# Two transformer layers with attention, convolution, feed-forward and mixture of experts

A Trainium2 kernel in raw Bass, and a series of changes to it. Each change is traced through the code, then its result is given.

The sync engine streams weight tiles into two `raw` buffers; the scalar engine makes `w_hi`, the vector engine makes `w_lo` by subtraction, and the tensor engine multiplies them into two alternating halves of `psT`. Activations and scratch data share `pool`, whose 256-column chunks are reused from phase to phase. During the "ffn" groups gpsimd loads ada tiles, the scalar engine scales them in place, gpsimd adds them into `ADACC`, the tensor engine reduces that into `psP`, and the vector engine copies the sums into `mod`. Norms square on the scalar engine, sum on the tensor engine and finish on the vector engine. Every order between engines comes from explicit semaphores with running counts, such as `used`, `lo_done`, `emptied`, `sums_part` and `ada_used`.

## The inputs

The reference program's inputs, by name, type and shape:

~~~text
x: float32 [1, 256, 2048]
mem: float32 [1, 256, 2048]
mix_norm_g: float32 [1, 2048]
mem_norm_g: float32 [1, 2048]
w_in: float32 [1, 2048, 12288]
gate_b: float32 [1, 6144]
conv_w: float32 [1, 31, 1024]
conv_b: float32 [1, 1024]
conv_ln_g: float32 [1, 1024]
conv_ln_b: float32 [1, 1024]
w_conv_out: float32 [1, 1024, 2048]
rel_bias: float32 [1, 16, 513]
w_attn_out: float32 [1, 1024, 2048]
w_mem_kv: float32 [1, 2048, 2048]
w_mem_out: float32 [1, 1024, 2048]
w_o: float32 [1, 2048, 2048]
ffn_norm_g: float32 [1, 2048]
w_up: float32 [1, 2048, 11264]
ffn_conv_w: float32 [1, 3, 11264]
ffn_conv_b: float32 [1, 11264]
w_down: float32 [1, 5632, 2048]
final_norm_g: float32 [2048]
c_2: float32 [1, 2048]
rel_bias_2: float32 [32, 32]
router_w_2: float32 [2048, 16]
router_bias_2: float32 [16]
norm1_g_2: float32 [1, 2048]
norm2_g_2: float32 [1, 2048]
ada_w_2: float32 [1, 2048, 12288]
ada_b_2: float32 [1, 12288]
w_in_2: float32 [1, 2048, 5144]
nsa_pe_k_2: float32 [1, 32, 64]
nsa_pe_v_2: float32 [1, 32, 64]
nsa_cmp_w1_k_2: float32 [1, 2048, 128]
nsa_cmp_w2_k_2: float32 [1, 128, 64]
nsa_cmp_w1_v_2: float32 [1, 2048, 128]
nsa_cmp_w2_v_2: float32 [1, 128, 64]
sinks_2: float32 [1, 8]
mix_norm_g_2: float32 [1, 4, 512]
w_out_2: float32 [1, 2048, 2048]
exp_w_gate_2: float32 [1, 16, 2048, 512]
exp_w_up_2: float32 [1, 16, 2048, 512]
exp_w_down_2: float32 [1, 16, 512, 2048]
final_g_2: float32 [2048]
~~~

## The kernel

This version passes the check below. Parts that the changes do not touch are left out, as marked.

~~~python
from contextlib import ExitStack, contextmanager
import numpy as np
import concourse.bass as bass
from concourse import mybir
F32 = mybir.dt.float32
F32R = mybir.dt.float32r
U32 = mybir.dt.uint32
ALU = mybir.AluOpType
ACT = mybir.ActivationFunctionType
AX = mybir.AxisListType
P = 128
S = 256
D = 2048
DC = D // P
HALF = D // 2
HC = HALF // P
TAPS = 31
PAD = TAPS - 1
DFF = 5632
FC = DFF // P
G1 = FC // 4
NE = 16
EPS = 1e-6
NEG = -1e30
NCMP = (S - 32) // 16 + 1
RAW = 2
SPL = 4
AHEAD = SPL - 1
POOLC = 75
PHASES = [("km", HC, "A"), ("vm", HC, "A"), ("qm", HC, "A"), ("q", HC, "A"), ("k", HC, "A"),
# ... lines 31 to 42 left out
OWN = owners()
NT = len(OWN)
BASE = {}
# ... lines 46 to 49 left out
PARAMS = [("mem_norm_g", 16), ("mix_norm_g", 16), ("ffn_norm_g", 16), ("final_norm_g", 16),
# ... lines 51 to 53 left out
PCOL = {}
# ... lines 55 to 58 left out
NPAR = _at
class Tile:
    def __init__(self, k, i=None, n=0, body=None):
        self.k, self.i, self.n, self.body = k, i, n, k if body is None else body
    def __add__(self, m):
        return Tile(self.k + m, self.i, self.n, self.body)
    def plus(self, value, slope):
        return value if self.i is None else value + slope * self.i
    def count(self):
        return self.plus(self.k + 1, self.n)
    def emptied(self, who):
        if self.i is None:
            return OWN[:max(self.k + 1, 0)].count(who)
        each = OWN[self.body:self.body + self.n].count(who)
        if each == 0:
            return OWN[:self.k + 1 + self.n].count(who)
        return OWN[:self.k + 1 + self.n].count(who) - each + each * self.i
class Tally:
    def __init__(self, sem):
        self.sem, self.n, self.i, self.per = sem, 0, None, 0
    def value(self):
        return self.n if self.i is None else self.n + self.per * self.i
    def add(self, ins):
        ins.then_inc(self.sem, 1)
        self.n += 1
        return self.value()
    @contextmanager
    def loop(self, i, per, rounds):
        self.i, self.per, began = i, per, self.n
        yield
        assert self.n - began == per, (self.n - began, per)
        self.i, self.n = None, began + per * rounds
def wait(eng, sem, value):
    if not isinstance(value, int) or value > 0:
        eng.wait_ge(sem, value)
KV_ORDER = [0, 4, 1, 5, 2, 6, 3, 7]
MEM_UNITS = [dict(kind="mem", q=2 * h, k=2 * h, v=2 * h) for h in range(4)]
LOCAL_UNITS = [dict(kind="local", q=h // 2, half=h % 2, k=h // 2, v=h // 2, head=h) for h in range(16)]
# ... lines 97 to 112 left out
SECOND_UNITS = second_units()
ALL_UNITS = MEM_UNITS + LOCAL_UNITS + SECOND_UNITS
def bias_dmas(unit):
    return {"mem": 0, "cmp": 0, "local": 4}.get(unit["kind"], 2)
def bias_total(u):
    return sum(bias_dmas(x) for x in ALL_UNITS[u % 2:u + 1:2])
NORMS = [("mem", 16), ("x", 16), ("lnmean", 8), ("lnvar", 8), ("ffn", 16), ("final", 16),
         ("norm1", 16), ("mixa", 4), ("mixb", 4), ("mixc", 4), ("mixd", 4), ("norm2", 16), ("final2", 16)]
NORM_AT = {n: k for k, (n, _) in enumerate(NORMS)}
# ... lines 122 to 129 left out
SPLITS = [("mem", 16), ("x", 16), ("oa", 8), ("om", 8), ("cv", 8), ("merged", 16), ("ffn", 16),
          ("norm1", 16), ("mixa", 4), ("mixb", 4), ("mixc", 4), ("mixd", 4), ("norm2", 16)]
SPLIT_AT, _at = {}, 0
for _name, _n in SPLITS:
    SPLIT_AT[_name] = (_at, _n)
    _at += _n
def split_end(name):
    return sum(SPLIT_AT[name])
ADA_STEPS = {step: j for j, step in enumerate([0, 2, 3, 5, 6, 8, 9, 11])}
def build(nc, tiles, ada_tiles, x_d, mem_d, params_d, rel_rev, onehot_d, maskrow_d, ident_d,
          cmpmask_d, tab_d, sinks_d, rbias_d, router_d, gd_d, w1_d, w2_d, pe_d, grp_d, out, fbias_d, comb_d):
    with ExitStack() as ctx:
        def sb(name, shape, dt=F32):
            return ctx.enter_context(nc.sbuf_tensor(name, shape, dt))
        def ps(name, shape):
            return ctx.enter_context(nc.psum_tensor(name, shape, F32))
        def sem(name):
            return ctx.enter_context(nc.semaphore(name))
# ... lines 148 to 172 left out
        hi_done, lo_done, used = sem("tile_hi_done"), sem("tile_lo_done"), sem("tile_multiplied")
        emptied = {"A": sem("sums_emptied_act"), "D": sem("sums_emptied_dve")}
        L = {n: sem(f"loaded_{n}") for n in
             ("par", "mem", "x", "x_again", "ident", "tables", "sinks", "w1", "cmp", "gd", "router", "comb")}
        names = ["ones_set", "squares_ready", "sums_part", "variance_ready", "std_ready", "normed_ready",
                 "act_hi_ready", "act_lo_ready", "scores_ready", "max_ready", "exp_ready", "recip_ready",
                 "probs_ready", "probs_transposed", "probs_copied", "pv_ready", "head_out", "centered",
                 "conv_in", "conv_done", "dve_step", "merged_ready", "taps_done",
                 "silu_done", "pairs_read", "hidden_hi", "hidden_lo", "ada_used", "ada_added", "ada_scaled", "ada_summed",
                 "ada_sums", "ada_copied", "bias_rows", "bias_rows_copied",
                 "bias_rows_stored", "gd_hi", "gd_lo", "gd_sums", "gd_ready", "cmp_in", "cmp_hidden",
                 "cmp_gelu", "cmp_tanh", "cmp_out", "cmp_ready", "cv_silu", "router_hi",
                 "router_lo", "router_sums", "affinity", "combine", "combine_tr", "combine_copied",
                 "combine_stored", "y_ready", "output_stored", "final_ready", "masks_set", "c_act",
                 "first_out", "mean_sums", "cmp_sums", "cmp_out_used"]
        W = {n: sem(n) for n in names}
        bias_landed = [sem(f"bias_landed{i}") for i in range(2)]
        ada_landed = [sem(f"ada_landed{i}") for i in range(2)]
        def pc(name, j=None, n=1):
            at, width = PCOL[name]
            if j is None:
                return par[:, at:at + width]
            return par[:, at + j:at + j + n] if isinstance(j, int) else par[:, bass.ds(j + at, n)]
        def chunks(a, n):
            return pool[:, a:a + n, :]
        def flat(a, n):
            return pool[:, a:a + n, :].rearrange("p c s -> p (c s)")
        X, MEMX, KM, VM = 0, 16, 32, 40
        QM, Q, CV = 48, 56, 64
        K, V = 16, 24
        SQ = 64
        SQLN = 48
        GLU = 44
        B0, B1, B2 = 0, 16, 32
        H = 32
        ADA, ADACC = 0, 16
        US, YS, HF = 20, 25, 48
        PRE = 0
        Q2, K2, V2, W1, KP = 0, 16, 48, 64, 30
        SC1, SC2 = (0, 8, 12), (60, 28, 68)
        Y, COMB, ES = 0, 16, 52
        GDRAW, RRAW = 60, 60
# ... lines 215 to 217 left out
        def one(name, src, c):
            return cv[:, c, :] if name in ("cv", "lnvar") else pool[:, src + c, :]
        us = flat(US, 5)[:, 0:4 * (S + 2)].rearrange("p (c s) -> p c s", c=4)
        _cols = [0]
        def col(n):
            _cols[0] += n
            return small[:, _cols[0] - n:_cols[0]]
# ... lines 225 to 236 left out
        c_x, c_u, c_g = col(2 * NCMP), col(2 * NCMP), col(2 * NCMP)
        def gate_col(part, qt, j):
            return gd[:, 24 * qt + j:24 * qt + j + 1]
        block = ctx.enter_context(nc.Block())
        @block.sync
        def _(sp):
            def load_tile(t):
                wait(sp, lo_done, (t + -RAW).count())
                sp.dma_start(raw[:, t.k % RAW, :], tiles[t.k if t.i is None else t.i * t.n + t.k])\
                    .then_inc(landed[t.k % RAW], 16)
            def toeplitz(dst, dram, base, rows, cols, slot):
                sp.dma_start(dst, bass.AP(dram.tensor, base, [[dram.shape[2] - 1, rows], [1, cols]]))\
                    .then_inc(bias_landed[slot], 16)
            def load_bias(units, u, at, scratch):
# ... lines 251 to 260 left out
                else:
                    base = unit["row"] * P * 512 + 255
                    toeplitz(b0[:, 0:P], fbias_d, base, P, P, slot)
                    toeplitz(b1[:, :], fbias_d, base - P, P, S, slot)
            def load_tiles(first, end):
                with sp.Fori(0, (end - first) // 4) as i:
                    for k in range(4):
                        load_tile(Tile(first + k, i, 4))
# ... lines 269 to 285 left out
        def _(act):
            def split(t):
                if t.i is None and t.k >= NT:
                    return
                wait(act, used, (t + -SPL).count())
                act.wait_ge(landed[t.k % RAW], t.plus(16 * (t.k // RAW + 1), 16 * (t.n // RAW)))
                nc.scalar.activation(w_hi[:, t.k % SPL, :], raw[:, t.k % RAW, :], ACT.Copy).then_inc(hi_done, 1)
            def sums(t, n=S):
                act.wait_ge(used, t.count())
                return psT[:, t.k % 2, 0:n]
            def linear(name, n, dest, scale):
                peeled = 4 if name == "km" else 0
                for k in range(peeled):
                    split(Tile(k + AHEAD))
                    nc.scalar.activation(pool[:, dest + k, :], sums(Tile(k)), ACT.Copy, scale=scale)\
                        .then_inc(emptied["A"], 1)
                with act.Fori(0, (n - peeled) // 4) as i:
                    for k in range(4):
                        t = Tile(BASE[name] + peeled + k, i, 4)
                        split(t + AHEAD)
                        nc.scalar.activation(pool[:, bass.ds(i * 4 + (dest + peeled + k), 1), :], sums(t), ACT.Copy,
                                             scale=scale).then_inc(emptied["A"], 1)
            def others(name, n):
                with act.Fori(0, n // 4) as i:
                    for k in range(4):
                        split(Tile(BASE[name] + k, i, 4) + AHEAD)
            def norm(name, src, sq=SQ):
                n = dict(NORMS)[name]
                for g in range(n // 4):
                    at = SQ_AT[name] + g
                    wait(act, W["sums_part"], at - 1)
                    nc.scalar.activation(chunks(sq + 4 * (at % 2), 4), (cv[:, 4 * g:4 * g + 4, :] if name == "lnvar" else chunks(src + 4 * g, 4)),
                                         ACT.Square).then_inc(W["squares_ready"], 1)
                act.wait_ge(W["variance_ready"], NORM_AT[name] + 1)
                nc.scalar.activation(var[:, :], var[:, :], ACT.Sqrt).then_inc(W["std_ready"], 1)
            def hi(name, src, dst, bias=None, pre=None):
                for c in range(SPLIT_AT[name][1]):
                    if pre:
                        act.wait_ge(W["normed_ready"], PRE_AT[pre] + c + 1)
                    nc.scalar.activation(a_hi[:, dst + c, :], one(name, src, c), ACT.Identity,
                                         bias=zero if bias is None else bias[:, c:c + 1])\
                        .then_inc(W["act_hi_ready"], 1)
# ... lines 328 to 389 left out
            with act.Fori(0, 4) as i:
                for k in range(12):
                    t = Tile(BASE["gates"] + k, i, 12)
                    split(t + AHEAD)
                    nc.scalar.activation(pool[:, bass.ds(12 * i + k, 1), :], sums(t), ACT.Sigmoid,
                                         bias=pc("gate_b", 12 * i + k)).then_inc(emptied["A"], 1)
            hi("oa", Q, 8)
            hi("om", QM, 0)
# ... lines 398 to 401 left out
            for c in range(HC):
                act.wait_ge(W["normed_ready"], PRE_AT["lnvar"] + c + 1)
                nc.scalar.activation(cv[:, c, :], cv[:, c, :], ACT.Silu,
                                     bias=pc("ln_b", c)).then_inc(W["cv_silu"], 1)
            act.wait_ge(W["cv_silu"], HC)
            act.wait_ge(used, BASE["ym"])
# ... lines 408 to 412 left out
            others("wo", DC)
            act.wait_ge(emptied["D"], OWN[:BASE["ffn"]].count("D"))
            norm("ffn", H)
            act.wait_ge(used, BASE["ffn"])
            hi("ffn", PRE, 0, pre="ffn")
            def ada_scale(j, g):
                act.wait_ge(ada_landed[j % 2], 64 * g + 16 * (j // 2 + 1))
                for r in range(2):
                    part = flat(ADA + 8 * (j % 2) + 4 * r, 4)
                    ins = nc.scalar.activation(part, part, ACT.Copy, scale=cact[:, 2 * j + r:2 * j + r + 1])
                ins.then_inc(W["ada_scaled"], 1)
            def ffn_up(t, g, half, row):
                for k in range(4):
                    split(t + k + AHEAD)
                    f = 8 * g + (4 * half + k)
                    if k % 2 == 0:
                        act.wait_ge(W["pairs_read"], 4 * g + (2 * half + k // 2 + 1))
                    src = sums(t + k)
                    nc.scalar.activation(us[:, k, 2:2 + S], src, ACT.Copy)
                    nc.scalar.activation(pool[:, YS + k, :], src, ACT.Identity, scale=row("fconv_w", 2 * 88 + f),
                                         bias=row("fconv_b", f)).then_inc(emptied["A"], 1)
                    if k % 2:
                        act.wait_ge(W["taps_done"], 8 * g + (4 * half + k + 1))
                        nc.scalar.activation(pool[:, YS + k, :], pool[:, YS + k, :], ACT.Silu)\
                            .then_inc(W["silu_done"], 1)
                    if isinstance(g, int):
                        ada_scale(4 * half + k, 0)
                    elif 8 * half + k in ADA_STEPS:
                        ada_scale(ADA_STEPS[8 * half + k], g)
            def expert_up(t, g, half, row):
                for k in range(4):
                    split(t + k + AHEAD)
                    if k % 2 == 0:
                        act.wait_ge(W["pairs_read"], 4 * g + (4 * G1 + 2 * half + k // 2 + 1))
                    nc.scalar.activation(pool[:, ES + k, :], sums(t + k), ACT.Copy if k % 2 else ACT.Silu)\
                        .then_inc(emptied["A"], 1)
            def hidden_hi(t, g, before):
                act.wait_ge(W["pairs_read"], 4 * g + (4 * before + 6))
                act.wait_ge(used, t.count())
                nc.scalar.activation(h_hi[:, :, :], chunks(HF, 4), ACT.Copy).then_inc(W["hidden_hi"], 1)
            def groups(name, up, n, before, ada):
                b = BASE[name]
                for half in range(2):
                    up(Tile(b + 4 * half), 0, half, pc)
                hidden_hi(Tile(b + 7), 0, before)
                with act.Fori(0, n - 1) as i:
                    t = Tile(b + 8, i, 12)
                    up(t, i + 1, 0, pc)
                    for k in range(4):
                        split(t + 4 + k + AHEAD)
                        if ada and 4 + k in ADA_STEPS:
                            ada_scale(ADA_STEPS[4 + k], i + 1)
                    up(t + 8, i + 1, 1, pc)
                    hidden_hi(t + 11, i + 1, before)
                for k in range(4):
                    split(Tile(b + 12 * n - 4 + k) + AHEAD)
                    if ada:
                        ada_scale(2 * k, n)
                        ada_scale(2 * k + 1, n)
            act.wait_ge(L["par"], 16)
            nc.scalar.activation(cact[:, :], pc("c"), ACT.Silu).then_inc(W["c_act"], 1)
            act.wait_ge(W["c_act"], 1)
            groups("ffn", ffn_up, G1, 0, True)
            act.wait_ge(emptied["D"], OWN[:BASE["q2"]].count("D"))
            norm("final", H)
            act.wait_ge(W["normed_ready"], PRE_AT["norm1"])
            norm("norm1", H)
            act.wait_ge(used, BASE["q2"])
            hi("norm1", PRE, 0, bias=mod[:, 0:16], pre="norm1")
            linear("q2", 16, Q2, 1.0 / 8)
            linear("k2", 12, K2, 1.0)
            linear("v2", 8, V2, 1.0)
            act.wait_ge(L["gd"], 16)
# ... lines 486 to 512 left out
            act.wait_ge(W["combine_tr"], 1)
            nc.scalar.activation(pool[0:NE, RRAW + 2, :], psP[0:NE, 0:S], ACT.Copy).then_inc(W["combine_copied"], 1)
            groups("moe", expert_up, NE, G1, False)
            act.wait_ge(W["first_out"], DC)
            norm("final2", H)
        @block.tensor
        def _(pe):
            def begin(t):
                pe.wait_ge(lo_done, t.count())
                for who in "AD":
                    wait(pe, emptied[who], (t + -2).emptied(who))
# ... lines 524 to 529 left out
            def feature_major(t):
                begin(t)
                for k in range(DC):
                    last = three(psT[:, t.k % 2, 0:S], t, a_hi[:, k, :], a_lo[:, k, :], k, k == 0, k == DC - 1)
                last.then_inc(used, 1)
# ... lines 535 to 553 left out
            def down(t):
                begin(t)
                for n in range(4):
                    for k in range(4):
                        last = three(psT[:, t.k % 2, n * S:n * S + S], t, h_hi[:, k, :], h_lo[:, k, :],
                                     4 * n + k, k == 0, k == 3)
                last.then_inc(used, 1)
            def tiles_of(name, n, multiply, *args):
                peeled = 4 if name in ("km", "ya") else 0
                for k in range(peeled):
                    multiply(Tile(BASE[name] + k), *args)
                with pe.Fori(0, (n - peeled) // 4) as i:
                    for k in range(4):
                        multiply(Tile(BASE[name] + peeled + k, i, 4), *args)
            def norm(name, sq=SQ):
                n = dict(NORMS)[name]
                wait(pe, W["variance_ready"], NORM_AT[name])
                for g in range(n // 4):
                    at = SQ_AT[name] + g
                    pe.wait_ge(W["squares_ready"], at + 1)
                    for c in range(4):
                        last = nc.tensor.matmul(psN, ones[:, :], pool[:, sq + 4 * (at % 2) + c, :],
                                                start=g == 0 and c == 0, stop=g == n // 4 - 1 and c == 3)
                    last.then_inc(W["sums_part"], 1)
            def outs_before(units, u):
                return sum(x.get("part") in (None, 2) for x in units[:u])
# ... lines 580 to 661 left out
            for c in range(HC):
                last = nc.tensor.matmul(psN, ones[:, :], cv[:, c, :], start=c == 0, stop=c == HC - 1)
            last.then_inc(W["mean_sums"], 1)
            norm("lnvar", SQLN)
            pe.wait_ge(W["act_lo_ready"], split_end("oa"))
            tiles_of("ya", HC, half_width, 8)
            pe.wait_ge(W["act_lo_ready"], split_end("om"))
            tiles_of("ym", HC, half_width, 0)
            pe.wait_ge(W["act_lo_ready"], split_end("cv"))
            tiles_of("yc", HC, half_width, 8)
            pe.wait_ge(W["act_lo_ready"], split_end("merged"))
            tiles_of("wo", DC, feature_major)
            norm("ffn")
            pe.wait_ge(W["act_lo_ready"], split_end("ffn"))
            def ada_reduce(g):
                pe.wait_ge(W["ada_used"], 8 * g + 8)
                for m in range(8):
                    last = nc.tensor.matmul(psP[:, m:m + 1], flat(ADACC, 4)[:, m * P:m * P + P], ones[:, 0:1],
                                            start=True, stop=True)
                last.then_inc(W["ada_sums"], 1)
            def groups(name, n, before, ada):
                b = BASE[name]
                for k in range(8):
                    feature_major(Tile(b + k))
                with pe.Fori(0, n - 1) as i:
                    t = Tile(b + 8, i, 12)
                    for k in range(4):
                        feature_major(t + k)
                        if ada and k == 0:
                            ada_reduce(i)
                    pe.wait_ge(W["hidden_lo"], i + (before + 1))
                    for k in range(4):
                        down(t + 4 + k)
                    for k in range(4):
                        feature_major(t + 8 + k)
                if ada:
                    ada_reduce(n - 1)
                pe.wait_ge(W["hidden_lo"], before + n)
                for k in range(4):
                    down(Tile(b + 12 * n - 4 + k))
            groups("ffn", G1, 0, True)
            norm("final")
            ada_reduce(G1)
            pe.wait_ge(L["tables"], 48)
            pe.wait_ge(W["ada_copied"], G1 + 1)
            nc.tensor.matmul(psP[0:32, :], flat(Q2, 1)[0:32, 0:32], flat(Q2 + 1, 2)[0:32, :], start=True, stop=True)\
                .then_inc(W["bias_rows"], 1)
            norm("norm1")
            pe.wait_ge(W["act_lo_ready"], split_end("norm1"))
            tiles_of("q2", 16, feature_major)
            tiles_of("k2", 12, feature_major)
            tiles_of("v2", 8, token_major)
            feature_major(Tile(BASE["mixed2"]))
            for k in range(1, 4):
# ... lines 716 to 719 left out
            def narrow(n):
                for tt in range(2):
                    for k in range(DC):
                        xh, xl = a_hi[:, k, tt * P:tt * P + P], a_lo[:, k, tt * P:tt * P + P]
                        dst = psO[:, tt * n:tt * n + n]
                        nc.tensor.matmul(dst, xh, hh[:, k * n:k * n + n], start=k == 0, stop=False)
                        nc.tensor.matmul(dst, xh, hl[:, k * n:k * n + n], start=False, stop=False)
                        last = nc.tensor.matmul(dst, xl, hh[:, k * n:k * n + n], start=False, stop=k == DC - 1)
                return last
            pe.wait_ge(W["variance_ready"], NORM_AT["norm1"] + 1)
            narrow(24).then_inc(W["gd_sums"], 1)
            for r in range(2):
                pe.wait_ge(W["cmp_in"], r + 1)
                wait(pe, W["cmp_sums"], r)
                for part in range(2):
                    pe.wait_ge(L["w1"], 32 * (2 * r + part + 1))
                    for j in range(2):
                        for i in range(16):
# ... lines 738 to 756 left out
            for m in range(4):
                if m == 0:
                    pe.wait_ge(W["head_out"], 52)
                norm("mix" + "abcd"[m])
            pe.wait_ge(W["act_lo_ready"], split_end("mixd"))
            tiles_of("wout", DC, feature_major)
            norm("norm2")
            pe.wait_ge(W["act_lo_ready"], split_end("norm2"))
            pe.wait_ge(W["router_lo"], 1)
            pe.wait_ge(W["variance_ready"], NORM_AT["norm2"] + 1)
            narrow(NE).then_inc(W["router_sums"], 1)
            pe.wait_ge(W["combine"], 1)
            for tt in range(2):
                last = nc.tensor.transpose(psP[0:NE, tt * P:tt * P + P], comb[:, tt * NE:tt * NE + NE], ident[:, :])
            last.then_inc(W["combine_tr"], 1)
            groups("moe", NE, G1, False)
            pe.wait_ge(W["affinity"], 1)
            norm("final2")
        @block.vector
        def _(dve):
            step = Tally(W["dve_step"])
            def link(ins):
                dve.wait_ge(step.sem, step.add(ins))
            def lo(t):
                if t.i is None and t.k >= NT:
                    return
                dve.wait_ge(hi_done, t.count())
                nc.vector.tensor_tensor(w_lo[:, t.k % SPL, :], raw[:, t.k % RAW, :],
                                        w_hi[:, t.k % SPL, :].bitcast(F32), ALU.subtract).then_inc(lo_done, 1)
            def others(name, n):
                with dve.Fori(0, n // 4) as i:
                    for k in range(4):
                        lo(Tile(BASE[name] + k, i, 4) + AHEAD)
            def root(name, width):
                m = NORM_AT[name]
                dve.wait_ge(W["sums_part"], SQ_AT[name] + dict(NORMS)[name] // 4)
                nc.vector.tensor_scalar(var[:, :], psN, 1.0 / width, EPS, ALU.mult, ALU.add)\
                    .then_inc(W["variance_ready"], 1)
                dve.wait_ge(W["std_ready"], m + (1 if m < NORM_AT["lnmean"] else 0))
                link(nc.vector.reciprocal(rstd[:, :], var[:, :]))
            def normed(name, src, dst, gain):
                for c in range(dict(NORMS)[name]):
                    nc.vector.scalar_tensor_tensor(one(name, dst, c), one(name, src, c), gain[:, c:c + 1],
                                                   rstd[:, :], ALU.mult, ALU.mult).then_inc(W["normed_ready"], 1)
            def act_lo(name, src, dst, bias=None):
                for c in range(SPLIT_AT[name][1]):
# ... lines 803 to 807 left out
            def attend(units, at, scratch, q0):
                n = len(units)
                for u in range(n + 5):
# ... lines 811 to 822 left out
                    if u < n:
# ... lines 824 to 846 left out
                        j = 2 * ((at + u) % 4)
                        nc.vector.tensor_scalar(nmx[:, j:j + 2], mx[:, j:j + 2], -1.0, None, ALU.mult).then_inc(W["max_ready"], 1)
                    if 1 <= u < n + 1:
                        v = u - 1
# ... lines 851 to 870 left out
                        ins.then_inc(W["recip_ready"], 1)
            nc.vector.memset(ones[:, :], 1.0).then_inc(W["ones_set"], 1)
            nc.vector.memset(zero, 0.0).then_inc(W["ones_set"], 1)
            nc.vector.memset(w8, -3.0e38).then_inc(W["ones_set"], 1)
# ... lines 875 to 893 left out
            with dve.Fori(0, HC // 2) as i:
                for k in range(4):
                    t = Tile(BASE["glu"] + k, i, 4)
                    lo(t + AHEAD)
                    if k % 2:
                        dve.wait_ge(emptied["A"], t.emptied("A"))
                        nc.vector.tensor_tensor(hp[:, bass.ds(2 * i + k // 2, 1), PAD:PAD + S], pool[:, GLU + k - 1, :],
                                                pool[:, GLU + k, :], ALU.mult).then_inc(W["conv_in"], 1)
            dve.wait_ge(W["conv_in"], 2 + HC)
            taps = [(j, tap) for j in range(2) for tap in range(TAPS)]
# ... lines 904 to 926 left out
            dve.wait_ge(W["mean_sums"], 1)
            nc.vector.tensor_scalar(rstd[:, :], psN, 1.0 / HALF, None, ALU.mult).then_inc(W["variance_ready"], 1)
            dve.wait_ge(W["variance_ready"], NORM_AT["lnmean"] + 1)
            for c in range(HC):
# ... lines 931 to 935 left out
            def gated(name, gates, into):
                with dve.Fori(0, HC // 4) as i:
                    for k in range(4):
# ... lines 939 to 941 left out
                        g = pool[:, bass.ds(8 * i + (gates + 2 * k), 2), :].rearrange("p c s -> p (c s)")
                        nc.vector.tensor_tensor(g, psT[:, t.k % 2, 0:2 * S], g, ALU.mult).then_inc(emptied["D"], 1)
                        if into is not None:
                            m = pool[:, bass.ds(8 * i + (into + 2 * k), 2), :].rearrange("p c s -> p (c s)")
# ... lines 946 to 955 left out
            dve.wait_ge(L["x_again"], 16)
            with dve.Fori(0, DC // 4) as i:
                for k in range(4):
                    t = Tile(BASE["wo"] + k, i, 4)
# ... lines 960 to 964 left out
            root("ffn", D)
            normed("ffn", H, PRE, pc("ffn_norm_g"))
            act_lo("ffn", PRE, 0)
            nc.vector.memset(us[:, :, 0:2], 0.0).then_inc(W["pairs_read"], 2)
            def ada_copy(g):
                dve.wait_ge(W["ada_sums"], g + 1)
                dst = mod[:, 8 * g:8 * g + 8] if isinstance(g, int) else mod[:, bass.ds(8 * g, 8)]
                nc.vector.tensor_copy(dst, psP[:, 0:8]).then_inc(W["ada_copied"], 1)
            def ffn_up(t, k, g, half):
                f = 8 * g + (4 * half + k)
                dve.wait_ge(emptied["A"], (t + k).emptied("A"))
                y = pool[:, YS + k, :]
                link(nc.vector.scalar_tensor_tensor(y, us[:, k, 1:1 + S], pc("fconv_w", 88 + f), y, ALU.mult, ALU.add))
                nc.vector.scalar_tensor_tensor(y, us[:, k, 0:S], pc("fconv_w", f), y, ALU.mult, ALU.add)\
                    .then_inc(W["taps_done"], 1)
                if k % 2:
                    dve.wait_ge(W["silu_done"], 4 * g + (2 * half + k // 2 + 1))
                    nc.vector.tensor_tensor(pool[:, HF + 2 * half + k // 2, :], y, pool[:, YS + k - 1, :], ALU.mult)\
                        .then_inc(W["pairs_read"], 1)
            def expert_up(t, k, g, half):
                if k % 2:
# ... lines 986 to 988 left out
                    link(nc.vector.tensor_tensor(h, pool[:, ES + k - 1, :], pool[:, ES + k, :], ALU.mult))
                    nc.vector.tensor_tensor(h, h, w, ALU.mult).then_inc(W["pairs_read"], 1)
            def add_down(t, k, acc):
                dve.wait_ge(used, (t + k).count())
                a = flat(acc + 4 * k, 4)
                nc.vector.tensor_tensor(a, psT[:, (t + k).k % 2, :], a, ALU.add).then_inc(emptied["D"], 1)
            def hidden_lo(g):
                dve.wait_ge(W["hidden_hi"], g + 1)
                nc.vector.tensor_tensor(h_lo[:, :, :], chunks(HF, 4), h_hi[:, :, :].bitcast(F32), ALU.subtract)\
                    .then_inc(W["hidden_lo"], 1)
                dve.wait_ge(W["hidden_lo"], g + 1)
            def groups(name, up, n, before, acc, ada, links):
                b = BASE[name]
                for k in range(8):
                    lo(Tile(b + k) + AHEAD)
                    up(Tile(b + 4 * (k // 4)), k % 4, 0, k // 4)
                hidden_lo(before)
                with dve.Fori(0, n - 1) as i:
                    with step.loop(i, links, n - 1):
                        t = Tile(b + 8, i, 12)
                        for k in range(12):
                            lo(t + k + AHEAD)
                            if 4 <= k < 8:
                                add_down(t + 4, k - 4, acc)
                            else:
                                up(t + 4 * (k // 4), k % 4, i + 1, k // 8)
                            if ada and k == 1:
                                ada_copy(i)
                        hidden_lo(i + (before + 1))
                if ada:
                    ada_copy(n - 1)
                for k in range(4):
                    lo(Tile(b + 12 * n - 4 + k) + AHEAD)
                    add_down(Tile(b + 12 * n - 4), k, acc)
            groups("ffn", ffn_up, G1, 0, H, True, 8)
            dve.wait_ge(emptied["D"], OWN[:BASE["q2"]].count("D"))
            root("final", D)
            normed("final", H, H, pc("final_norm_g"))
            ada_copy(G1)
            dve.wait_ge(W["ada_copied"], G1 + 1)
            link(nc.vector.tensor_tensor(mod[:, :], mod[:, :], pc("ada_b"), ALU.add))
            nc.vector.scalar_tensor_tensor(scale1[:, :], mod[:, 16:32], 1.0, pc("norm1_g"), ALU.add, ALU.mult)
            link(nc.vector.scalar_tensor_tensor(scale2[:, :], mod[:, 64:80], 1.0, pc("norm2_g"), ALU.add, ALU.mult))
            dve.wait_ge(W["bias_rows"], 1)
            nc.vector.tensor_tensor(flat(Q2 + 5, 2)[0:32, :], psP[0:32, :], flat(Q2 + 3, 2)[0:32, :], ALU.add)\
                .then_inc(W["bias_rows_copied"], 1)
            root("norm1", D)
            dve.wait_ge(W["bias_rows_stored"], 16)
            normed("norm1", H, PRE, scale1)
            act_lo("norm1", PRE, 0, bias=mod[:, 0:16])
            others("q2", 16)
            others("k2", 12)
# ... lines 1041 to 1050 left out
            for r in range(2):
# ... lines 1052 to 1066 left out
                link(nc.vector.tensor_scalar(c_u, c_u, 0.044715, 1.0, ALU.mult, ALU.add))
                nc.vector.tensor_tensor(c_u, c_u, c_x, ALU.mult).then_inc(W["cmp_gelu"], 1)
                dve.wait_ge(W["cmp_tanh"], r + 1)
                link(nc.vector.scalar_tensor_tensor(c_g, c_u, 1.0, c_x, ALU.add, ALU.mult))
                nc.vector.tensor_scalar(c_g, c_g, 0.5, None, ALU.mult).then_inc(W["cmp_gelu"], 1)
                dve.wait_ge(W["cmp_out"], r + 1)
                if r == 0:
# ... lines 1074 to 1088 left out
            with dve.Fori(0, DC // 4) as i:
                for k in range(4):
# ... lines 1091 to 1094 left out
                    nc.vector.scalar_tensor_tensor(h, psT[:, t.k % 2, 0:S], mod[:, bass.ds(4 * i + (32 + k), 1)], h,
                                                   ALU.mult, ALU.add).then_inc(emptied["D"], 1)
            dve.wait_ge(emptied["D"], OWN[:BASE["moe"]].count("D"))
            root("norm2", D)
# ... lines 1099 to 1104 left out
            for tt in range(2):
# ... lines 1106 to 1127 left out
                link(nc.vector.tensor_tensor(emask, emask, score, ALU.add))
                link(nc.vector.tensor_tensor_reduce(out=score, in0=emask, in1=af, scale=1.0, scalar=0.0, op0=ALU.mult,
                                                    op1=ALU.add, accum_out=gi))
                link(nc.vector.reciprocal(gi, gi))
                ins = nc.vector.tensor_scalar(cb, score, gi, None, ALU.mult)
                if tt == 0:
                    link(ins)
            ins.then_inc(W["combine"], 1)
            dve.wait_ge(L["comb"], 16)
            dve.wait_ge(W["y_ready"], 1)
            groups("moe", expert_up, NE, G1, Y, False, 4)
            dve.wait_ge(emptied["D"], OWN.count("D"))
            for c in range(DC):
                nc.vector.scalar_tensor_tensor(pool[:, H + c, :], pool[:, Y + c, :], mod[:, 80 + c:81 + c],
                                               pool[:, H + c, :], ALU.mult, ALU.add).then_inc(W["first_out"], 1)
            dve.wait_ge(W["first_out"], DC)
            root("final2", D)
            for c in range(DC):
                nc.vector.scalar_tensor_tensor(pool[:, H + c, :], pool[:, H + c, :], pc("final2_g", c), rstd[:, :],
                                               ALU.mult, ALU.mult).then_inc(W["final_ready"], 1)
        @block.gpsimd
        def _(pl):
            def attend(units, at, scratch):
                for u, unit in enumerate(units):
                    pl.wait_ge(W["recip_ready"], at + u + 1)
                    for qt in range(2):
# ... lines 1154 to 1165 left out
            for slot in range(2):
                nc.gpsimd.memset(pool[0:64, SC1[2] + 2 * slot, 64:P], NEG)
                ins = nc.gpsimd.memset(pool[0:64, SC1[2] + 1 + 2 * slot, 192:S], NEG)
            ins.then_inc(W["masks_set"], 1)
            attend(MEM_UNITS, 0, SC1)
            attend(LOCAL_UNITS, 4, SC1)
            pl.wait_ge(W["merged_ready"], HC)
            pl.dma_start(chunks(H, DC), x_d).then_inc(L["x_again"], 16)
            pl.wait_ge(W["act_lo_ready"], split_end("merged"))
            pl.dma_start(flat(GDRAW, 2)[:, 0:384], gd_d).then_inc(L["gd"], 16)
            pl.wait_ge(W["act_lo_ready"], split_end("ffn"))
            for s in range(2):
                pl.dma_start(flat(ADA + 8 * s, 8), ada_tiles[s]).then_inc(ada_landed[s], 16)
            added = Tally(W["ada_added"])
            def ada_group(g, loads):
                acc = flat(ADACC, 4)
                for j in range(8):
                    parts = [flat(ADA + 8 * (j % 2) + 4 * r, 4) for r in range(2)]
                    pl.wait_ge(W["ada_scaled"], 8 * g + (j + 1))
                    if j == 0:
                        if not isinstance(g, int) or g > 0:
                            pl.wait_ge(W["ada_sums"], g)
                        ins = nc.gpsimd.tensor_tensor(acc, parts[0], parts[1], ALU.add)
                    else:
                        pl.wait_ge(added.sem, added.add(nc.gpsimd.tensor_tensor(acc, acc, parts[0], ALU.add)))
                        ins = nc.gpsimd.tensor_tensor(acc, acc, parts[1], ALU.add)
                    ins.then_inc(W["ada_used"], 1)
                    pl.wait_ge(W["ada_used"], 8 * g + (j + 1))
                    if j + 2 < 8 or loads:
                        pl.dma_start(flat(ADA + 8 * (j % 2), 8), ada_tiles[8 * g + (j + 2)])\
                            .then_inc(ada_landed[j % 2], 16)
            ada_group(0, True)
            with pl.Fori(0, G1 - 1) as i:
                with added.loop(i, 7, G1 - 1):
                    ada_group(i + 1, True)
            ada_group(G1, False)
            pl.wait_ge(W["ada_used"], 8 * (G1 + 1))
            pl.dma_start(flat(Q2, 1)[0:32, 0:32], tab_d).then_inc(L["tables"], 16)
            pl.dma_start(flat(Q2 + 1, 2)[0:32, :], onehot_d).then_inc(L["tables"], 16)
            pl.dma_start(flat(Q2 + 3, 2)[0:32, :], maskrow_d).then_inc(L["tables"], 16)
            pl.wait_ge(W["hidden_lo"], G1)
            pl.dma_start(flat(28, 1)[:, 0:64], w2_d[0]).then_inc(L["cmp"], 16)
            pl.dma_start(flat(28, 1)[:, 64:P], w2_d[0]).then_inc(L["cmp"], 16)
# ... lines 1209 to 1213 left out
            pl.wait_ge(W["bias_rows_stored"], 16)
            pl.wait_ge(W["act_lo_ready"], split_end("norm1"))
            for n in range(4):
                wait(pl, W["cmp_hidden"], n)
# ... lines 1218 to 1222 left out
            pl.wait_ge(W["act_lo_ready"], split_end("norm2"))
            nc.gpsimd.memset(chunks(Y, DC), 0.0).then_inc(W["y_ready"], 1)
            pl.wait_ge(W["combine_copied"], 1)
            pl.dma_start(comb_d, pool[0:NE, RRAW + 2, :]).then_inc(W["combine_stored"], 16)
            pl.wait_ge(W["combine_stored"], 16)
            pl.dma_start(chunks(COMB, NE), comb_d.partition_broadcast(P)).then_inc(L["comb"], 16)
            pl.wait_ge(L["comb"], 16)
SMALL_LOADS = 6
INPUTS = ["tiles", "ada_tiles", "x", "mem", "params", "rel_rev", "onehot", "maskrow", "ident", "cmpmask",
          "tab", "sinks", "rbias", "router", "gd", "w1", "w2", "pe", "grp"]
def bucket(dist):
    dist = np.maximum(dist, 0)
    large = 16 + (np.log(np.maximum(dist, 1).astype(np.float32) / np.float32(16))
                  / np.float32(np.log(2048 / 16)) * np.float32(16)).astype(np.int32)
    return np.where(dist < 16, dist, np.minimum(large, 31))
def constants():
# ... lines 1239 to 1248 left out
    grp = np.tile(np.concatenate([np.arange(NE) // 4, np.arange(NE)]), (P, 1))
    return dict(onehot=onehot, maskrow=maskrow, ident=np.eye(P, dtype=np.float32),
                cmpmask=cmpmask.astype(np.float32), grp=grp.astype(np.float32))
def layout(a):
    def chunk_cols(v):
        return v.reshape(-1, P).T
    def fm(x):
        return np.ascontiguousarray(x.T.reshape(-1, P, x.shape[0]).transpose(1, 0, 2))
    def cut(w, kc, nc_):
        k, n = w.shape
        t = w.reshape(k // (kc * P), kc, P, n // (nc_ * P), nc_, P)
        return t.transpose(3, 0, 2, 4, 1, 5).reshape(-1, P, 2048)
    def down(w):
        k, n = w.shape
        t = w.reshape(k // 512, 4, P, n // 512, 4, P)
        return t.transpose(0, 3, 2, 4, 1, 5).reshape(-1, P, 2048)
    def pairs(a_, b_):
        return np.stack([a_, b_], axis=1).reshape(-1, P, 2048)
# ... lines 1267 to 1282 left out
    def heads(w):
        return w.reshape(D, 8, 64)[:, KV_ORDER].reshape(D, 512)
    def rows(w):
        w = w.reshape(4, 8, 64, -1).copy()
        for m in (1, 3):
            w[m] = w[m][KV_ORDER]
        return w.reshape(D, -1)
# ... lines 1290 to 1312 left out
    out["rel_rev"] = np.tile(a["rel_bias"][0][:, None, ::-1], (1, 64, 1))
# ... lines 1314 to 1318 left out
    def w1(w):
        return w[0].reshape(2, 16, 64, P).transpose(0, 2, 1, 3).reshape(2, 64, 2048)
# ... lines 1321 to 1325 left out
def kernel(**inputs):
# ... lines 1327 to 1331 left out
    for name in INPUTS:
        arrays[name + "_dram"] = np.ascontiguousarray(laid[name])
        args.append(nc.dram_tensor(name + "_dram", laid[name].shape, F32, kind="ExternalInput").ap())
    out = nc.dram_tensor("out_dram", (P, DC, S), F32, kind="ExternalOutput").ap()
    fbias = nc.dram_tensor("bias_rows_dram", (32, P, 512), F32, kind="Internal").ap()
    comb = nc.dram_tensor("combine_dram", (NE, S), F32, kind="Internal").ap()
# ... lines 1338 to 1342 left out
~~~

## The check

Each version is built for the chip and then run in the instruction-level simulator with its race detector on. The run must end, and the outputs must be finite and agree with the reference within bounds. A version can fail by a data race (a PSUM bank conflict among them), a semaphore race, a deadlock, NaN or inf, wrong values, a read of memory that it has not written, or a refusal by the build. The simulator fills memory that was never written with NaN and refuses most reads of bytes that still belong to an earlier tile.

## Change 1, to the kernel above

~~~diff
--- before.py
+++ after.py
@@ -135,7 +135,7 @@
     _at += _n
 def split_end(name):
     return sum(SPLIT_AT[name])
-ADA_STEPS = {step: j for j, step in enumerate([0, 2, 3, 5, 6, 8, 9, 11])}
+ADA_STEPS = {step: j for j, step in enumerate([1, 2, 4, 5, 6, 8, 9, 10])}
 def build(nc, tiles, ada_tiles, x_d, mem_d, params_d, rel_rev, onehot_d, maskrow_d, ident_d,
           cmpmask_d, tab_d, sinks_d, rbias_d, router_d, gd_d, w1_d, w2_d, pe_d, grp_d, out, fbias_d, comb_d):
     with ExitStack() as ctx:
@@ -187,7 +187,7 @@
                  "first_out", "mean_sums", "cmp_sums", "cmp_out_used"]
         W = {n: sem(n) for n in names}
         bias_landed = [sem(f"bias_landed{i}") for i in range(2)]
-        ada_landed = [sem(f"ada_landed{i}") for i in range(2)]
+        ada_landed = [sem(f"ada_landed{i}") for i in range(4)]
         def pc(name, j=None, n=1):
             at, width = PCOL[name]
             if j is None:
@@ -205,7 +205,7 @@
         GLU = 44
         B0, B1, B2 = 0, 16, 32
         H = 32
-        ADA, ADACC = 0, 16
+        ADA, ADACC = (0, 8, 52, 62), 16
         US, YS, HF = 20, 25, 48
         PRE = 0
         Q2, K2, V2, W1, KP = 0, 16, 48, 64, 30
@@ -416,9 +416,9 @@
             act.wait_ge(used, BASE["ffn"])
             hi("ffn", PRE, 0, pre="ffn")
             def ada_scale(j, g):
-                act.wait_ge(ada_landed[j % 2], 64 * g + 16 * (j // 2 + 1))
+                act.wait_ge(ada_landed[j % 4], 32 * g + 16 * (j // 4 + 1))
                 for r in range(2):
-                    part = flat(ADA + 8 * (j % 2) + 4 * r, 4)
+                    part = flat(ADA[j % 4] + 4 * r, 4)
                     ins = nc.scalar.activation(part, part, ACT.Copy, scale=cact[:, 2 * j + r:2 * j + r + 1])
                 ins.then_inc(W["ada_scaled"], 1)
             def ffn_up(t, g, half, row):
@@ -474,9 +474,9 @@
             act.wait_ge(W["c_act"], 1)
             groups("ffn", ffn_up, G1, 0, True)
             act.wait_ge(emptied["D"], OWN[:BASE["q2"]].count("D"))
-            norm("final", H)
+            norm("final", H, US)
             act.wait_ge(W["normed_ready"], PRE_AT["norm1"])
-            norm("norm1", H)
+            norm("norm1", H, US)
             act.wait_ge(used, BASE["q2"])
             hi("norm1", PRE, 0, bias=mod[:, 0:16], pre="norm1")
             linear("q2", 16, Q2, 1.0 / 8)
@@ -687,7 +687,7 @@
                     t = Tile(b + 8, i, 12)
                     for k in range(4):
                         feature_major(t + k)
-                        if ada and k == 0:
+                        if ada and k == 1:
                             ada_reduce(i)
                     pe.wait_ge(W["hidden_lo"], i + (before + 1))
                     for k in range(4):
@@ -700,13 +700,13 @@
                 for k in range(4):
                     down(Tile(b + 12 * n - 4 + k))
             groups("ffn", G1, 0, True)
-            norm("final")
+            norm("final", US)
             ada_reduce(G1)
             pe.wait_ge(L["tables"], 48)
             pe.wait_ge(W["ada_copied"], G1 + 1)
             nc.tensor.matmul(psP[0:32, :], flat(Q2, 1)[0:32, 0:32], flat(Q2 + 1, 2)[0:32, :], start=True, stop=True)\
                 .then_inc(W["bias_rows"], 1)
-            norm("norm1")
+            norm("norm1", US)
             pe.wait_ge(W["act_lo_ready"], split_end("norm1"))
             tiles_of("q2", 16, feature_major)
             tiles_of("k2", 12, feature_major)
@@ -1012,7 +1012,7 @@
                                 add_down(t + 4, k - 4, acc)
                             else:
                                 up(t + 4 * (k // 4), k % 4, i + 1, k // 8)
-                            if ada and k == 1:
+                            if ada and k == 2:
                                 ada_copy(i)
                         hidden_lo(i + (before + 1))
                 if ada:
@@ -1174,13 +1174,13 @@
             pl.wait_ge(W["act_lo_ready"], split_end("merged"))
             pl.dma_start(flat(GDRAW, 2)[:, 0:384], gd_d).then_inc(L["gd"], 16)
             pl.wait_ge(W["act_lo_ready"], split_end("ffn"))
-            for s in range(2):
-                pl.dma_start(flat(ADA + 8 * s, 8), ada_tiles[s]).then_inc(ada_landed[s], 16)
+            for s in range(4):
+                pl.dma_start(flat(ADA[s], 8), ada_tiles[s]).then_inc(ada_landed[s], 16)
             added = Tally(W["ada_added"])
             def ada_group(g, loads):
                 acc = flat(ADACC, 4)
                 for j in range(8):
-                    parts = [flat(ADA + 8 * (j % 2) + 4 * r, 4) for r in range(2)]
+                    parts = [flat(ADA[j % 4] + 4 * r, 4) for r in range(2)]
                     pl.wait_ge(W["ada_scaled"], 8 * g + (j + 1))
                     if j == 0:
                         if not isinstance(g, int) or g > 0:
@@ -1191,9 +1191,9 @@
                         ins = nc.gpsimd.tensor_tensor(acc, acc, parts[1], ALU.add)
                     ins.then_inc(W["ada_used"], 1)
                     pl.wait_ge(W["ada_used"], 8 * g + (j + 1))
-                    if j + 2 < 8 or loads:
-                        pl.dma_start(flat(ADA + 8 * (j % 2), 8), ada_tiles[8 * g + (j + 2)])\
-                            .then_inc(ada_landed[j % 2], 16)
+                    if j + 4 < 8 or loads:
+                        pl.dma_start(flat(ADA[j % 4], 8), ada_tiles[8 * g + (j + 4)])\
+                            .then_inc(ada_landed[j % 4], 16)
             ada_group(0, True)
             with pl.Fori(0, G1 - 1) as i:
                 with added.loop(i, 7, G1 - 1):
~~~

The change gives the ada tiles four buffers in place of two, with a semaphore each, moves the squares of the "final" and "norm1" norms to `US`, and shifts `ADA_STEPS`, `ada_reduce` and `ada_copy`. Two things are to be checked: whether the chunks from 52 and 62 are free throughout the ada groups, and whether the `ada_landed`, `ada_used` and `ada_sums` waits can all be met in the new order.

`ADA` places slot 2 on chunks 52–59 and slot 3 on 62–69. Beside them the "ffn" groups use `ADACC` at 16–19, `US` and `YS` at 20–28, `H` at 32–47, `HF` at 48–51 and the `gd_d` load at 60–61. `root("ffn", D)` waits until the squares at 64–71 are summed, and gpsimd loads behind `split_end("ffn")`, which follows it. The later squares go to 20–27, after `hidden_hi` has waited for `pairs_read` 4*10 + 6 = 46, every increment made so far (2 + 4*11). `linear("v2", 8, V2, 1.0)` needs `normed("norm1", ...)`, behind `ada_copy(G1)` and so behind `ada_used` 96. Both ranges are free.

Each slot gets 24 loads, 384 counts, and the last wait asks 32*11 + 32 = 384. In group g, scales 0–3 use loads issued in group g − 1. Scale 4, at step 6, uses a load issued after the add that needs `ada_sums` g. That reduce follows the step 1 tile and needs 8*g adds, whose scales precede the iteration. `ada_copy` at `k == 2` needs the same reduce. No circle closes.

Verdict: it passes the check.

Result: the version passed the check.

## Change 2, to the kernel above

~~~diff
--- before.py
+++ after.py
@@ -1020,6 +1020,7 @@
                 for k in range(4):
                     lo(Tile(b + 12 * n - 4 + k) + AHEAD)
                     add_down(Tile(b + 12 * n - 4), k, acc)
+            dve.wait_ge(W["c_act"], 1)
             groups("ffn", ffn_up, G1, 0, H, True, 8)
             dve.wait_ge(emptied["D"], OWN[:BASE["q2"]].count("D"))
             root("final", D)
@@ -1176,6 +1177,7 @@
             pl.wait_ge(W["act_lo_ready"], split_end("ffn"))
             for s in range(2):
                 pl.dma_start(flat(ADA + 8 * s, 8), ada_tiles[s]).then_inc(ada_landed[s], 16)
+            pl.wait_ge(W["c_act"], 1)
             added = Tally(W["ada_added"])
             def ada_group(g, loads):
                 acc = flat(ADACC, 4)
~~~

The change makes the vector engine wait for `c_act` before `groups("ffn", ...)` and makes gpsimd wait for it after issuing the first two ada loads. Two things are to be checked: whether the scalar engine reaches its increment of `c_act` without needing any work queued behind either new wait, and whether the loads that the first `ada_scale` calls wait for are issued independently of `c_act`.

The scalar engine's path to `c_act` is `norm("ffn", H)`, `act.wait_ge(used, BASE["ffn"])`, `hi("ffn", PRE, 0, pre="ffn")` and the wait for `L["par"]`. It needs `variance_ready` 5 from `root("ffn", D)` and the 16 `normed_ready` increments of `normed("ffn", H, PRE, ...)`. On the vector engine both stand ahead of `act_lo("ffn", PRE, 0)`, the `memset` of `us` and the new wait; the "wo" loop that feeds `used` is earlier still. `par` was already read by the scalar engine as `pc("gate_b", ...)`. So `c_act` needs nothing queued behind either wait.

The loop `for s in range(2)` issues tiles 0 and 1 before `pl.wait_ge(W["c_act"], 1)`, behind the `act_lo_ready` wait, which the vector engine fills ahead of its own wait. `ada_scale(0, 0)` and `ada_scale(1, 0)` each ask 16 of their `ada_landed` and get it. Tile 2 is issued inside `ada_group(0, True)`, but the scalar engine raises `c_act` before it calls `groups("ffn", ffn_up, G1, 0, True)`. The count stands at 1 and all three waiters ask for 1, so the groups proceed.

Verdict: it passes the check.

Result: the version passed the check.

## Change 3, on top of change 1

~~~diff
--- before.py
+++ after.py
@@ -206,6 +206,7 @@
         B0, B1, B2 = 0, 16, 32
         H = 32
         ADA, ADACC = (0, 8, 52, 62), 16
+        ADA_LAST, ADACC_LAST = 64, 56
         US, YS, HF = 20, 25, 48
         PRE = 0
         Q2, K2, V2, W1, KP = 0, 16, 48, 64, 30
@@ -466,9 +467,6 @@
                     hidden_hi(t + 11, i + 1, before)
                 for k in range(4):
                     split(Tile(b + 12 * n - 4 + k) + AHEAD)
-                    if ada:
-                        ada_scale(2 * k, n)
-                        ada_scale(2 * k + 1, n)
             act.wait_ge(L["par"], 16)
             nc.scalar.activation(cact[:, :], pc("c"), ACT.Silu).then_inc(W["c_act"], 1)
             act.wait_ge(W["c_act"], 1)
@@ -673,10 +671,10 @@
             tiles_of("wo", DC, feature_major)
             norm("ffn")
             pe.wait_ge(W["act_lo_ready"], split_end("ffn"))
-            def ada_reduce(g):
+            def ada_reduce(g, acc=ADACC):
                 pe.wait_ge(W["ada_used"], 8 * g + 8)
                 for m in range(8):
-                    last = nc.tensor.matmul(psP[:, m:m + 1], flat(ADACC, 4)[:, m * P:m * P + P], ones[:, 0:1],
+                    last = nc.tensor.matmul(psP[:, m:m + 1], flat(acc, 4)[:, m * P:m * P + P], ones[:, 0:1],
                                             start=True, stop=True)
                 last.then_inc(W["ada_sums"], 1)
             def groups(name, n, before, ada):
@@ -701,9 +699,8 @@
                     down(Tile(b + 12 * n - 4 + k))
             groups("ffn", G1, 0, True)
             norm("final", US)
-            ada_reduce(G1)
             pe.wait_ge(L["tables"], 48)
-            pe.wait_ge(W["ada_copied"], G1 + 1)
+            pe.wait_ge(W["ada_copied"], G1)
             nc.tensor.matmul(psP[0:32, :], flat(Q2, 1)[0:32, 0:32], flat(Q2 + 1, 2)[0:32, :], start=True, stop=True)\
                 .then_inc(W["bias_rows"], 1)
             norm("norm1", US)
@@ -770,6 +767,7 @@
                 last = nc.tensor.transpose(psP[0:NE, tt * P:tt * P + P], comb[:, tt * NE:tt * NE + NE], ident[:, :])
             last.then_inc(W["combine_tr"], 1)
             groups("moe", NE, G1, False)
+            ada_reduce(G1, ADACC_LAST)
             pe.wait_ge(W["affinity"], 1)
             norm("final2")
         @block.vector
@@ -970,6 +968,10 @@
                 dve.wait_ge(W["ada_sums"], g + 1)
                 dst = mod[:, 8 * g:8 * g + 8] if isinstance(g, int) else mod[:, bass.ds(8 * g, 8)]
                 nc.vector.tensor_copy(dst, psP[:, 0:8]).then_inc(W["ada_copied"], 1)
+            def add_bias(g, end):
+                dve.wait_ge(W["ada_copied"], end)
+                m = mod[:, 8 * g:8 * end]
+                link(nc.vector.tensor_tensor(m, m, pc("ada_b")[:, 8 * g:8 * end], ALU.add))
             def ffn_up(t, k, g, half):
                 f = 8 * g + (4 * half + k)
                 dve.wait_ge(emptied["A"], (t + k).emptied("A"))
@@ -1024,9 +1026,7 @@
             dve.wait_ge(emptied["D"], OWN[:BASE["q2"]].count("D"))
             root("final", D)
             normed("final", H, H, pc("final_norm_g"))
-            ada_copy(G1)
-            dve.wait_ge(W["ada_copied"], G1 + 1)
-            link(nc.vector.tensor_tensor(mod[:, :], mod[:, :], pc("ada_b"), ALU.add))
+            add_bias(0, G1)
             nc.vector.scalar_tensor_tensor(scale1[:, :], mod[:, 16:32], 1.0, pc("norm1_g"), ALU.add, ALU.mult)
             link(nc.vector.scalar_tensor_tensor(scale2[:, :], mod[:, 64:80], 1.0, pc("norm2_g"), ALU.add, ALU.mult))
             dve.wait_ge(W["bias_rows"], 1)
@@ -1136,6 +1136,8 @@
             dve.wait_ge(L["comb"], 16)
             dve.wait_ge(W["y_ready"], 1)
             groups("moe", expert_up, NE, G1, Y, False, 4)
+            ada_copy(G1)
+            add_bias(G1, G1 + 1)
             dve.wait_ge(emptied["D"], OWN.count("D"))
             for c in range(DC):
                 nc.vector.scalar_tensor_tensor(pool[:, H + c, :], pool[:, Y + c, :], mod[:, 80 + c:81 + c],
@@ -1195,11 +1197,11 @@
                         pl.dma_start(flat(ADA[j % 4], 8), ada_tiles[8 * g + (j + 4)])\
                             .then_inc(ada_landed[j % 4], 16)
             ada_group(0, True)
-            with pl.Fori(0, G1 - 1) as i:
-                with added.loop(i, 7, G1 - 1):
+            with pl.Fori(0, G1 - 2) as i:
+                with added.loop(i, 7, G1 - 2):
                     ada_group(i + 1, True)
-            ada_group(G1, False)
-            pl.wait_ge(W["ada_used"], 8 * (G1 + 1))
+            ada_group(G1 - 1, False)
+            pl.wait_ge(W["ada_used"], 8 * G1)
             pl.dma_start(flat(Q2, 1)[0:32, 0:32], tab_d).then_inc(L["tables"], 16)
             pl.dma_start(flat(Q2 + 1, 2)[0:32, :], onehot_d).then_inc(L["tables"], 16)
             pl.dma_start(flat(Q2 + 3, 2)[0:32, :], maskrow_d).then_inc(L["tables"], 16)
@@ -1227,6 +1229,21 @@
             pl.wait_ge(W["combine_stored"], 16)
             pl.dma_start(chunks(COMB, NE), comb_d.partition_broadcast(P)).then_inc(L["comb"], 16)
             pl.wait_ge(L["comb"], 16)
+            acc = flat(ADACC_LAST, 4)
+            for j in range(8):
+                pl.dma_start(flat(ADA_LAST, 8), ada_tiles[8 * G1 + j]).then_inc(ada_landed[j % 4], 16)
+                pl.wait_ge(ada_landed[j % 4], 32 * G1 + 16 * (j // 4 + 1))
+                for r in range(2):
+                    part, c = flat(ADA_LAST + 4 * r, 4), cact[:, 2 * j + r:2 * j + r + 1]
+                    if j == 0 and r == 0:
+                        pl.wait_ge(added.sem, added.add(nc.gpsimd.tensor_scalar(acc, part, c, 1.0, ALU.mult, ALU.mult)))
+                        continue
+                    pl.wait_ge(added.sem, added.add(nc.gpsimd.tensor_scalar(part, part, c, 1.0, ALU.mult, ALU.mult)))
+                    ins = nc.gpsimd.tensor_tensor(acc, acc, part, ALU.add)
+                    if r == 0:
+                        pl.wait_ge(added.sem, added.add(ins))
+                ins.then_inc(W["ada_used"], 1)
+                pl.wait_ge(W["ada_used"], 8 * G1 + j + 1)
 SMALL_LOADS = 6
 INPUTS = ["tiles", "ada_tiles", "x", "mem", "params", "rel_rev", "onehot", "maskrow", "ident", "cmpmask",
           "tab", "sinks", "rbias", "router", "gd", "w1", "w2", "pe", "grp"]
~~~

The change moves the last ada group to the end of gpsimd's program, with buffers `ADA_LAST` and `ADACC_LAST`, and reduces it and adds its bias after the "moe" groups. Two things are to be checked: whether chunks 56–59 and 64–71 have no other user while gpsimd works there, and whether `ada_landed`, `ada_used` and `ada_sums` reach the awaited counts before `mod[:, 88:96]` is read.

While gpsimd works there, the "moe" groups hold `Y` 0–15, `COMB` 16–31, `H` 32–47, `HF` 48–51 and `ES` 52–55; `RRAW + 2` is chunk 62. The "norm2" squares at 64–71 were summed before `root("norm2", D)` passed, and gpsimd has waited for `split_end("norm2")` after it. The next writer of 64–71 is `norm("final2", H)`, behind `first_out` 16. The vector engine raises `first_out` after `ada_copy(G1)`, which needs `ada_sums` 12, hence `ada_reduce(G1, ADACC_LAST)`, hence `ada_used` 96. That reduce is the one reader of 56–59 outside gpsimd. Both ranges are gpsimd's alone.

Groups 0–10 take 88 tiles, 22 loads per slot, so each `ada_landed` stands at 352 = 32*11. The last waits ask 368 for j 0–3 and 384 for j 4–7, with one load of 16 issued before each. Each next load follows `ada_used` 88 + j + 1, so `ADA_LAST` is read out. `ada_used` ends at 96, `ada_sums` and `ada_copied` at 12. `add_bias(G1, G1 + 1)` then links before `mod[:, 80 + c:81 + c]` is read.

Verdict: it passes the check.

Result: the version passed the check.

## Change 4, on top of change 1

~~~diff
--- before.py
+++ after.py
@@ -476,7 +476,7 @@
             act.wait_ge(emptied["D"], OWN[:BASE["q2"]].count("D"))
             norm("final", H, US)
             act.wait_ge(W["normed_ready"], PRE_AT["norm1"])
-            norm("norm1", H, US)
+            norm("norm1", H)
             act.wait_ge(used, BASE["q2"])
             hi("norm1", PRE, 0, bias=mod[:, 0:16], pre="norm1")
             linear("q2", 16, Q2, 1.0 / 8)
@@ -706,7 +706,7 @@
             pe.wait_ge(W["ada_copied"], G1 + 1)
             nc.tensor.matmul(psP[0:32, :], flat(Q2, 1)[0:32, 0:32], flat(Q2 + 1, 2)[0:32, :], start=True, stop=True)\
                 .then_inc(W["bias_rows"], 1)
-            norm("norm1", US)
+            norm("norm1")
             pe.wait_ge(W["act_lo_ready"], split_end("norm1"))
             tiles_of("q2", 16, feature_major)
             tiles_of("k2", 12, feature_major)
~~~

The change puts the squares of the "norm1" norm back at the default `SQ`, in both the scalar and the tensor engine's program, while "final" stays at `US`. Two things are to be checked: whether gpsimd's reads of the ada buffer at chunk 62 in `ada_group(G1, False)` are ordered before the scalar engine's first "norm1" squares, and whether both engines address the same chunks for each group.

`ADA[3]` is 62, so at j = 7 `ada_group(G1, False)` reads its parts from chunks 62–65 and 66–69, once `ada_scaled` is 8*11 + 8. `SQ` is 64, so the "norm1" squares fill 64–67 and 68–71 in turn, and either half lies over those parts. The scalar engine's wait before them asks `normed_ready` for `PRE_AT["norm1"]`, the count reached by `normed("final", H, H, ...)`. The vector engine issues that ahead of `ada_copy(G1)`, so no wait for the last reduce stands behind it. The `sums_part` wait of the first "norm1" squares covers sums of "final", which the tensor engine issues ahead of `ada_reduce(G1)`. The newest gpsimd work the scalar engine has awaited is the landing of ada tile 95, a load issued after the adds of j = 3. Nothing orders the adds of j = 7 before the first `ACT.Square`, which can overwrite a scaled part that gpsimd has still to read. This is a data race on `pool`.

Both engines now default to `SQ` and form `sq + 4 * (at % 2)` from the same `SQ_AT[name] + g`. Their addresses agree; the order against gpsimd is what breaks.

Verdict: it fails with a data race.

Result: the version failed with a data race.

~~~text
RaceCondition: Single-core race (core 0)
WRITE(pool) without proper synchronization with prior op READ(pool) which is Pool instruction #332, but this WRITE is only synchronized with Pool instructions through #324.
Prior Instruction I-16099 :  PL TensorTensor wait:S[ada_scaled]>=96 out=[dt.float32@pool_set+4096:[[19200, 128], [1, 1024]]] in=[dt.float32@pool_set+4096:[[19200, 128], [1, 1024]], dt.float32@pool_set+15872:[[19200, 128], [1, 1024]]] op=AluOpType.add  update:S[ada_added]++1
Current Instruction I-2064 : ACT Activation wait:S[sums_part]>=17 out=[dt.float32@pool_set+16384:[[19200, 128], [1, 1024]]] in=[dt.float32@pool_set+8192:[[19200, 128], [1, 1024]], 0, 1, 0] func=ActivationFunctionType.Square  update:S[squares_ready]++1
~~~

## Change 5, on top of change 1

~~~diff
--- before.py
+++ after.py
@@ -706,7 +706,7 @@
             pe.wait_ge(W["ada_copied"], G1 + 1)
             nc.tensor.matmul(psP[0:32, :], flat(Q2, 1)[0:32, 0:32], flat(Q2 + 1, 2)[0:32, :], start=True, stop=True)\
                 .then_inc(W["bias_rows"], 1)
-            norm("norm1", US)
+            norm("norm1")
             pe.wait_ge(W["act_lo_ready"], split_end("norm1"))
             tiles_of("q2", 16, feature_major)
             tiles_of("k2", 12, feature_major)
~~~

The change makes the tensor engine's `norm("norm1")` read its squares from the default `SQ` and leaves the scalar engine's `norm("norm1", H, US)` as it is. Two things are to be checked: whether the chunks that the tensor engine sums into `psN` are those the scalar engine fills before raising `squares_ready`, and whether every earlier write to chunks 64–71 is ordered before those matmuls.

The scalar engine's `norm("norm1", H, US)` writes `chunks(sq + 4 * (at % 2), 4)` with `sq` = 20, so its squares fill 20–23 and 24–27 before each `squares_ready`. The tensor engine's `norm("norm1")` takes `sq` = 64. After the same `squares_ready` counts, its 16 matmuls read `pool[:, sq + 4 * (at % 2) + c, :]`, chunks 64–71. The two ranges share no chunk, so `psN` receives none of the "norm1" squares.

The last printed writers of 64–71 are the ada loads and scales of slot 3, which cover 64–69, and the "ffn" squares, which remain in 70–71. `ada_reduce(G1)` made the tensor engine wait for `ada_used` 96, behind every load and scale, and it had itself awaited the "ffn" squares. These writes are ordered before the matmuls, and the semaphore counts still match, so the kernel runs on with old bytes.

`root("norm1", D)` turns that sum into `rstd`, and `normed("norm1", H, PRE, scale1)` multiplies every token by it. The factor is not the one that the token's present `H` calls for. The "q2", "k2" and "v2" products, and the layer built on them, are wrong.

Verdict: it gives wrong values.

Result: the version gave wrong values.

~~~text
output 0 (1, 256, 2048): relative error 8.022e-01 (under 2e-2 is asked for); farthest at (0, 226, 799): -76.09392547607422 for -11.65771484375
~~~
